# A change to a kernel

A Trainium2 kernel in raw Bass. Each change is traced through the code before it is run; then its result is given, and at the end why.

## The inputs

From the reference program:

~~~python
D_MODEL = 1024
BATCH = 1
SEQ = 256
DEPTH = 2
CHUNK = 64
Q_BLOCK = 128
EPS = 1e-6
POOL_WIDTH = D_MODEL // 4
POOL_WINDOWS = (2, 4, 8, 16)
POOL_GROUPS = len(POOL_WINDOWS)
POOL_GROUP_DIM = POOL_WIDTH // POOL_GROUPS
FOX_HEAD_DIM = 64
FOX_WIDTH = D_MODEL - POOL_WIDTH
FOX_HEADS = FOX_WIDTH // FOX_HEAD_DIM
SB_WIDTH = D_MODEL // 2
SB_HEAD_DIM = 64
SB_HEADS = SB_WIDTH // SB_HEAD_DIM
MLSTM_WIDTH = D_MODEL - SB_WIDTH
MLSTM_HEADS = 4
MLSTM_HEAD_DIM = MLSTM_WIDTH // MLSTM_HEADS
CONV_WIDTH = 4
D_FF = 7 * D_MODEL // 2
N_EXPERTS = 8
TOP_K = 2
EXPERT_ROWS = 128
EVEN_IN = POOL_WIDTH + 3 * FOX_WIDTH + FOX_HEADS
ODD_IN = 3 * SB_WIDTH + 4 * MLSTM_WIDTH + 2 * MLSTM_HEADS
kernel_name = 'hybrid_pool_fox_stickbreak_mlstm_moe_trunk'
F32 = jnp.float32
_drawn_inputs = setup_inputs
def setup_inputs(seed: int = 0) -> dict:
    key = jax.random.key(seed)
    ks = jax.random.split(key, 24)
    n_even = (DEPTH + 1) // 2
    n_odd = DEPTH // 2
    def dense(k, shape, fan_in):
        return jax.random.normal(k, shape, F32) * fan_in ** -0.5
    def gain(k, shape):
        return 1.0 + 0.1 * jax.random.normal(k, shape, F32)
    return {
        'x': jax.random.normal(ks[0], (BATCH, SEQ, D_MODEL), F32),
        'norm_mix_g': gain(ks[1], (DEPTH, D_MODEL)),
        'norm_ffn_g': gain(ks[2], (DEPTH, D_MODEL)),
        'norm_final_g': gain(ks[3], (D_MODEL,)),
        'ev_w_in': dense(ks[4], (n_even, D_MODEL, EVEN_IN), D_MODEL),
        'ev_b_forget': jax.random.uniform(ks[5], (n_even, FOX_HEADS), F32, 1.0, 6.0),
        'ev_pool_w': dense(ks[6], (n_even, POOL_GROUPS, POOL_GROUP_DIM, POOL_GROUP_DIM), POOL_GROUP_DIM),
        'ev_pool_scale': gain(ks[7], (n_even, POOL_WIDTH)),
        'ev_w_out': dense(ks[8], (n_even, D_MODEL, D_MODEL), D_MODEL),
        'ffn_w_gate': dense(ks[9], (n_even, D_MODEL, D_FF), D_MODEL),
        'ffn_w_up': dense(ks[10], (n_even, D_MODEL, D_FF), D_MODEL),
        'ffn_w_down': dense(ks[11], (n_even, D_FF, D_MODEL), D_FF),
        'od_w_in': dense(ks[12], (n_odd, D_MODEL, ODD_IN), D_MODEL),
        'od_b_igate': 0.1 * jax.random.normal(ks[13], (n_odd, MLSTM_HEADS), F32),
        'od_b_fgate': jax.random.uniform(ks[14], (n_odd, MLSTM_HEADS), F32, 3.0, 6.0),
        'od_conv_w': dense(ks[15], (n_odd, CONV_WIDTH, 2 * MLSTM_WIDTH), CONV_WIDTH),
        'od_head_norm_g': gain(ks[16], (n_odd, MLSTM_HEADS, MLSTM_HEAD_DIM)),
        'od_w_out': dense(ks[17], (n_odd, D_MODEL, D_MODEL), D_MODEL),
        'moe_w_router': dense(ks[18], (n_odd, D_MODEL, N_EXPERTS), D_MODEL),
        'moe_w_gate': dense(ks[19], (n_odd, N_EXPERTS, D_MODEL, D_FF), D_MODEL),
        'moe_w_up': dense(ks[20], (n_odd, N_EXPERTS, D_MODEL, D_FF), D_MODEL),
        'moe_w_down': dense(ks[21], (n_odd, N_EXPERTS, D_FF, D_MODEL), D_FF),
    }
def setup_inputs(seed=0):
    import zlib
    import numpy as np
    out = dict(_drawn_inputs(seed))
    spreads = {}
    factors = {'od_b_igate': 200.0}
    for name, (base, spread) in spreads.items():
        noise = np.random.default_rng([zlib.crc32(name.encode()), seed]).standard_normal(out[name].shape)
        drawn = base * np.exp(spread * noise) if base else spread * noise
        out[name] = __import__('jax').numpy.asarray(drawn.astype(out[name].dtype))
    for name, factor in factors.items():
        out[name] = (out[name] * factor).astype(out[name].dtype)
    return out
~~~

## The kernel

This version passes the check below. Parts that the changes do not touch are left out, as marked.

~~~python
from contextlib import ExitStack
import numpy as np
import concourse.bass as bass
from concourse import mybir
F32 = mybir.dt.float32
F32R = mybir.dt.float32r
I32 = mybir.dt.int32
ALU = mybir.AluOpType
ACT = mybir.ActivationFunctionType
AX = mybir.AxisListType.X
P = 128
SEQ = 256
T = SEQ // P
DM = 1024
DK = DM // P
EPS = 1e-6
POOL_WINDOWS = (2, 4, 8, 16)
POOL_W = DM // 4
HD = 64
# ... lines 20 to 22 left out
TAPS = 4
D_FF = 7 * DM // 2
FC = 512
NCH = D_FF // FC
NE = 8
GRP = 32
NG = 3
SLOTS = NG * GRP
NQ = P // GRP
# ... lines 32 to 36 left out
SPLITS = 3
PIECE = DM * SEQ // P
EVEN_PIECES = 10
ODD_PIECES = 14
WO_PIECES = 4
FFN_PIECES = 6 * NCH
N_WO0 = EVEN_PIECES
N_FFN = N_WO0 + WO_PIECES
N_ODD = N_FFN + FFN_PIECES
N_WO1 = N_ODD + ODD_PIECES
N_MOE = N_WO1 + WO_PIECES
assert (N_MOE + RAW_FIRST) % RAW == 0
PARTS = ((0, 2048), (2048, 1536))
WIDTHS = tuple(width // NQ for _, width in PARTS)
DPAIRS = tuple(width // (2 * P) for _, width in PARTS)
RING = 14 * PIECE
FULLS = 23
# ... lines 54 to 59 stand in the diff
C_USTR = 384
# ... lines 61 to 69 left out
V_POOL = 32
# ... lines 71 to 102 left out
    def fill(self, name, bank, signals=1):
        self.count[bank] += 1
        self.signals[bank] += signals
        self.uses[name] = (bank, self.count[bank], self.signals[bank])
# ... lines 107 to 111 left out
EVEN_JOBS = [EVEN_COLUMNS[c] for c in (1, 4, 7, 2, 5, 8, 3, 6, 9, 0)]
ODD_JOBS = [ODD_COLUMNS[c] for c in (0, 2, 4, 1, 3, 5) + tuple(range(6, ODD_PIECES))]
# ... lines 114 to 124 left out
FFN_ORDER = []
# ... lines 126 to 131 left out
    kind, c, h = key
# ... lines 133 to 136 left out
EXPERT_ORDER = [(kind, part, k) for part in range(len(PARTS)) for kind in "gu" for k in range(DK)]
# ... lines 138 to 141 left out
    kind, part, _ = key
    return PIECE if kind == "d" else PARTS[part][1]
def ends_a_product(key):
    kind, part, k = key
# ... lines 146 to 150 left out
    for key in EXPERT_ORDER:
# ... lines 152 to 163 left out
    before = (turn - 1) % TURNS
    return max(i for i, (t, a) in enumerate(PLACES)
               if t == before and a < at + piece_size(EXPERT_ORDER[j]) and a + piece_size(EXPERT_ORDER[i]) > at)
EXPERT_COUNTED = [k for k in EXPERT_ORDER if not ends_a_product(k)]
DN = DM // NQ
DOWN_ORDER = (2, 0, 1)
DOWN_BANKS = {0: 6, 1: 7, 2: 2}
FIRST_ITEMS = NE // 2
GATHERED = FIRST_ITEMS * SLOTS
def plan_banks():
    banks = Banks()
    def norm(j):
        for i in range(4):
            banks.fill(("norm", j, i), i)
# ... lines 178 to 237 left out
    norm(3)
    banks.fill("router_rows", 5)
# ... lines 240 to 246 stand in the diff
    for half in range(2):
        banks.fill(("sgt", half), 7)
# ... lines 249 to 258 left out
def build_trunk(nc, x_d, w, cst_d, out_d):
    uses, bank_fills_per_item, bank_signals_per_item = plan_banks()
    with ExitStack() as ctx:
        def sb(name, shape, dt=F32):
            return ctx.enter_context(nc.sbuf_tensor(name, shape, dt))
        def sem(name):
            return ctx.enter_context(nc.semaphore(name))
# ... lines 266 to 272 left out
        ffn_piece_used = sem("ffn_piece_used")
        expert_full = [sem(f"expert_full{i}") for i in range(FULLS)]
        expert_used = [sem(f"expert_used{q}") for q in range(NQ)]
        def ps(use):
            return bank[uses[use][0]][:, :]
        def filled(use, item=0):
            b, _, n = uses[use]
            return s_filled[b], n + item * bank_signals_per_item[b]
        def drained(use, item=0):
            b, n, _ = uses[use]
            return s_drained[b], n + item * bank_fills_per_item[b]
        def fill_sem(use):
            return s_filled[uses[use][0]]
        def drain_sem(use):
            return s_drained[uses[use][0]]
        def open_bank(pe, use, item=0):
            b, n, _ = uses[use]
            if n > 1:
                pe.wait_ge(s_drained[b], n - 1 + item * bank_fills_per_item[b])
# ... lines 292 to 301 left out
        hn = sb("hn", [P, T, DM])
# ... lines 303 to 306 left out
        g_row = sb("g_row", [P, DM])
# ... lines 308 to 310 left out
        w_small = sb("w_small", [P, DK, S_ALL])
        ws_h = sb("ws_h", [P, DK, S_ALL], F32R)
# ... lines 313 to 321 stand in the diff
        arena_at = nc.sbuf_base - ARENA * 4
# ... lines 323 to 329 stand in the diff
        mq_in = nc.alloc_sbuf_tensor_at("mq_in", [P, 4, SEQ], F32, offset=mix_h_at + 4 * SEQ * 4)
# ... lines 331 to 355 left out
        ml_w = sb_w
# ... lines 357 to 363 stand in the diff
        (fu, fe, flf, fnlf, fcum, fmax, fsum, finv, mu, me, ml_lf, m_rn_f, m_an, m_em, m_den, m_rden, m_ssq, m_inv,
# ... lines 365 to 387 left out
        g_loaded = sem("g_loaded")
# ... lines 389 to 394 left out
        down_begun = sem("down_begun")
# ... lines 396 to 403 stand in the diff
        gated_ready = sem("gated_ready")
        turned_ready = sem("turned_ready")
        ssq_ready = sem("ssq_ready")
        inv_ready = sem("inv_ready")
        rstd_ready = sem("rstd_ready")
        hn_ready = sem("hn_ready")
# ... lines 410 to 453 left out
        def used(n):
# ... lines 455 to 463 left out
            key = FFN_ORDER[n - N_FFN]
# ... lines 465 to 468 left out
        def split_done(n):
            return split_ready, n + 1
        def product(key):
            kind, part, _ = key
# ... lines 473 to 475 left out
        def wait_expert_used(eng, j, item):
            key = EXPERT_ORDER[j]
# ... lines 478 to 484 stand in the diff
            act.wait_ge(*raw_landed(n))
# ... lines 486 to 501 left out
            def done(self, ins):
                self.wait(self.mark(ins))
# ... lines 504 to 524 left out
        def _(sp):
# ... lines 526 to 531 left out
            def ffn_pieces(wg, wu, wd):
                for j, (kind, c, h) in enumerate(FFN_ORDER):
                    if kind == "d":
                        src = columns(wd, 0, 4 * c + 2 * h, 4 * c + 2 * h + 2, DM)
# ... lines 536 to 543 stand in the diff
                dst = ring[:, PLACES[j][1]:PLACES[j][1] + piece_size(EXPERT_ORDER[j])]
                if kind == "d":
                    first = PARTS[part][0] // P + 2 * k
                    return dst.rearrange("p (k f) -> p k f", k=2), columns(wt, 0, first, first + 2, DM)
                return dst.rearrange("p (k f) -> p k f", k=1), columns(wt, PARTS[part][0], k, k + 1, PARTS[part][1])
# ... lines 549 to 556 stand in the diff
            def later_turns(item, expert):
# ... lines 558 to 564 stand in the diff
                sp.dma_start(x[:, t, :], x_d[0, t * P:(t + 1) * P, :]).then_inc(x_loaded, 16)
            sp.dma_start(cst[:, :], cst_d[:, 0:C_BAND]).then_inc(cst_loaded, 16)
            for name, col, width, src_col in (("ev_w_in", S_F, FOX_H, EVEN_PIECES * SEQ),
                                              ("od_w_in", S_M, 2 * ML_H, ODD_PIECES * SEQ),
                                              ("moe_w_router", S_R, NE, 0)):
                sp.dma_start(w_small[:, :, col:col + width], columns(w[name][0], src_col, width=width)).then_inc(
# ... lines 571 to 580 left out
            wt = {kind: expert_weights(kind, 0) for kind in "gu"}
            for j in range(FIRST_TURN):
                if j < RAW:
                    sp.wait_ge(*split_done(N_MOE - RAW + j))
# ... lines 585 to 594 stand in the diff
            for over in range(NOVER):
                with sp.If(n_items > NE + over):
                    first_turn(extra[over], NE + over - 1)
                    later_turns(NE + over, extra[over])
            for t in range(T):
                sp.wait_ge(out_ready, t + 1)
                sp.dma_start(out_d[0, t * P:(t + 1) * P, :], hn[:, t, :]).then_inc(out_done, 16)
            sp.wait_ge(out_done, 16 * T)
        @block.tensor
# ... lines 604 to 619 stand in the diff
                return mm(out, l_low, r_high, start=False, stop=stop)
            def project(stage, n, jobs, base):
                use = (stage, n)
                pe.wait_ge(*split_done(base + n))
                open_bank(pe, use)
                wh, wl = piece(high, base + n, DK), piece(low, base + n, DK)
                for c in range(2):
                    for k in range(DK):
                        out = ps(use)[:, c * SEQ:(c + 1) * SEQ]
                        half = slice(c * P, (c + 1) * P)
                        first, final = k == 0, k == DK - 1
# ... lines 631 to 658 left out
            def output_piece(layer, base, j, tiles=(0, 1)):
                pe.wait_ge(*split_done(base + j))
                wh, wl = piece(high, base + j, 2), piece(low, base + j, 2)
                for n in range(2 * tiles[0], 2 * tiles[-1] + 2):
                    t, cols = n // 2, slice(n % 2 * 512, n % 2 * 512 + 512)
                    use = ("wout", layer, n)
                    if j == 0:
                        open_bank(pe, use)
                    for k in range(2):
                        last = mm3(ps(use), mix_h[:, 2 * j + k, t * P:(t + 1) * P],
                                   mix_l[:, 2 * j + k, t * P:(t + 1) * P], wh[:, k, cols], wl[:, k, cols],
                                   j == 0 and k == 0, j == WO_PIECES - 1 and k == 1)
                    if j == WO_PIECES - 1:
                        last.then_inc(fill_sem(use), 1)
                    elif n == 3:
                        last.then_inc(wo_piece_used, 1)
# ... lines 675 to 732 left out
            for n in range(FOX_AFTER + FOX_H + 2):
# ... lines 734 to 754 left out
                for g2 in range(2):
# ... lines 756 to 766 stand in the diff
                wh, wl = piece(high, n, DK), piece(low, n, DK)
                for j in (2 * h, 2 * h + 1):
# ... lines 769 to 771 left out
                    cols = slice((j % 2) * P, (j % 2 + 1) * P)
                    for k in range(DK):
                        if (g, c, j) == (0, 0, 0) and k % 2 == 0:
                            pe.wait_ge(*drained(("norm", 1, k // 2)))
                        last = mm3(ps(use)[:, g * SEQ:(g + 1) * SEQ], wh[:, k, cols], wl[:, k, cols], ht_h[:, k, :],
                                   ht_l[:, k, :], k == 0, k == DK - 1)
# ... lines 778 to 787 stand in the diff
                    for k in range(2):
                        a = (c % 2) * 4 + 2 * h + k
                        last = mm3(ps(("fdown", q)), f_act_h[:, a, t * P:(t + 1) * P], f_act_l[:, a, t * P:(t + 1) * P],
                                   wh[:, k, cols], wl[:, k, cols], c == 0 and h == 0 and k == 0,
                                   c == NCH - 1 and h == 1 and k == 1)
# ... lines 793 to 804 stand in the diff
                use = ("mrow", h)
# ... lines 806 to 870 left out
            for h in range(ML_H + 1):
# ... lines 872 to 877 left out
                if h:
# ... lines 879 to 883 left out
                    wt = ml_w[:, g % 4, :]
# ... lines 885 to 891 left out
            for h in range(ML_H):
                use = ("ml_t", h)
                open_bank(pe, use)
                for t in range(T):
# ... lines 896 to 905 stand in the diff
            pe.wait_ge(rsel_ready, 1)
# ... lines 907 to 912 left out
            mm(rk[:, 2 * NE:3 * NE], ones, r_sel[:, 1, :], start=False, stop=True).then_inc(fill_sem("rank"), 1)
            def expert_gate_up(j, item):
                key = EXPERT_ORDER[j]
                kind, part, k = key
# ... lines 917 to 929 stand in the diff
                        elif r == NG - 1:
                            ins.then_inc(expert_used[q], 1)
            def expert_down(j, item):
                key = EXPERT_ORDER[j]
                _, part, m = key
                at = PLACES[j][1]
                first = PARTS[part][0] // P + 2 * m
# ... lines 937 to 959 left out
            def gather(half, k):
                use = ("gather", half, k)
                open_bank(pe, use)
                for t in range(T):
                    for part in (hn_h, hn_l):
                        last = mm(ps(use)[:, 0:GATHERED], part[:, t, k * P:(k + 1) * P],
                                  sel_all[:, t, half * GATHERED:(half + 1) * GATHERED],
                                  start=t == 0 and part is hn_h, stop=t == T - 1 and part is hn_l)
                last.then_inc(fill_sem(use), 1)
            def combine(item):
# ... lines 970 to 973 left out
                for t in range(T):
                    for r in range(NG):
                        for q in range(NQ):
# ... lines 977 to 979 left out
                            rows = slice(q * GRP, (q + 1) * GRP)
                            last = mm(ps(use)[:, t * DN:(t + 1) * DN], sgt[rows, r, t * P:(t + 1) * P], y_e[rows, r, :],
                                      start=r == 0, stop=r == NG - 1)
                            if t == T - 1 and r == NG - 1:
                                last.then_inc(fill_sem(use), 1)
# ... lines 985 to 990 stand in the diff
                        if key == ("d", 1, 0):
                            pe.wait_ge(turned_ready, 2 * NG * item + 2 * NG)
                        expert_down(j, item)
                    else:
                        expert_gate_up(j, item)
                    if first and j < DK:
                        gather(1, j)
                    if key == ("g", 0, 1) and not first:
                        combine(item - 1)
                    if key == ("u", 0, 0):
                        pe.wait_ge(sel_ready, item + 1)
                        turned_selection(0, item)
                    if key == ("u", 0, 3):
                        turned_selection(1, item)
            def gather_extra(item):
# ... lines 1006 to 1015 left out
                    last.then_inc(over_gathered, 1)
# ... lines 1017 to 1029 stand in the diff
            with pe.Fori(NE, NITEM) as item:
                with pe.If(n_items > item):
# ... lines 1032 to 1035 left out
        def _(act):
            fn = nc.scalar.activation
# ... lines 1038 to 1041 left out
            def mix_high_part(chunk, use, scale=1.0):
# ... lines 1043 to 1054 stand in the diff
                    fn(ht_h[:, 2 * i:2 * i + 2, :], ps(("norm", j, i)).rearrange("p (k c) -> p k c", k=2),
                       ACT.Copy).then_inc(ht_high, 1)
            def log_of_1_plus_exp(v, ready, n, out_sem):
                act.wait_ge(ready, n)
                steps.done(fn(v, v, ACT.Exp))
                fn(v, v, ACT.Ln, bias=1.0).then_inc(out_sem, 1)
# ... lines 1061 to 1102 left out
                    fn(f_silu[:, j % 2, :], ps(("gu", c, j))[:, 0:SEQ], ACT.Silu).then_inc(fsilu_ready, 1)
# ... lines 1104 to 1153 left out
            for h in range(ML_H + 1):
# ... lines 1155 to 1157 left out
                if h:
                    g = h - 1
                    act.wait_ge(*drained(("ml_n", g)))
                    for t in range(T):
                        fn(sb_l[:, t, 0:P], ml_h[:, t, g * P:(g + 1) * P], ACT.Square,
                           accum_out=m_ssq[:, g, t:t + 1]).then_inc(mh_sq, 1)
                        act.wait_ge(mh_sq, 2 * g + t + 1)
            act.wait_ge(mh_inv, 1)
            fn(m_rstd, m_inv, ACT.Sqrt).then_inc(mh_rstd, 1)
            high_parts(N_WO1 + SPLITS)
            for h in range(ML_H):
                mix_high_part(4 + h, ("ml_t", h), vec[:, V_HEAD + h:V_HEAD + h + 1])
# ... lines 1170 to 1183 stand in the diff
                for r in range(NG):
# ... lines 1185 to 1187 left out
                        act.wait_ge(*drained(("mu", 0, r), item))
                    fn(m_silu[:, r, 0:WIDTHS[part]], ps(use)[:, 0:WIDTHS[part]], ACT.Silu).then_inc(drain_sem(use), 1)
            def expert_item(item, first=False):
                if first:
                    for k in range(DK):
                        gathered_rows(1, k)
                gate_silu(0, item)
                for half in range(2):
                    use = ("sgt", half)
                    act.wait_ge(*filled(use, item))
                    rows = 2 - half
                    fn(sgt[:, 2 * half:2 * half + rows, :],
                       ps(use)[:, 0:rows * SEQ].rearrange("p (r c) -> p r c", r=rows), ACT.Copy).then_inc(
                           drain_sem(use), 1)
                gate_silu(1, item)
                for r in DOWN_ORDER:
                    use = ("md", r)
                    act.wait_ge(*filled(use, item))
# ... lines 1206 to 1226 stand in the diff
            def as_rows(v):
# ... lines 1228 to 1237 left out
            for g in range(4):
                half = slice((g % 2) * HD, (g % 2 + 1) * HD)
# ... lines 1240 to 1259 left out
                mask_diagonals(ml_w[:, h % 4, :], u_inc, mw_masked)
# ... lines 1261 to 1281 stand in the diff
                    dve.wait_ge(ht_high, 4 * j + i + 1)
                    V.tensor_tensor(ht_l[:, 2 * i:2 * i + 2, :], ps(("norm", j, i)).rearrange("p (k c) -> p k c", k=2),
                                    ht_h[:, 2 * i:2 * i + 2, :].bitcast(F32), ALU.subtract).then_inc(
                                        drain_sem(("norm", j, i)), 1)
            def copy_rows(use, width):
                rows = use + "_rows"
# ... lines 1288 to 1292 left out
            def mix_low_part(chunk, use, number, scale=1.0):
                if number:
                    dve.wait_ge(mix_high, number)
                V.scalar_tensor_tensor(mix_l[:, chunk, :], ps(use)[:, 0:SEQ], scale, mix_h[:, chunk, :].bitcast(F32),
                                       ALU.mult, ALU.subtract).then_inc(drain_sem(use), 1)
            def drain_job(stage, jobs, n):
                dve.wait_ge(*filled((stage, n)))
# ... lines 1300 to 1315 stand in the diff
            norm_banks(0)
# ... lines 1317 to 1351 left out
            for n in range(FOX_AFTER + FOX_H + 2):
# ... lines 1353 to 1364 left out
                for g2 in range(2):
                    if h == POOL_STEP + g2:
                        dve.wait_ge(*filled(("pool", g2)))
                        V.tensor_copy(pooled[:, g2, :], ps(("pool", g2))[:, 0:SEQ]).then_inc(
                            drain_sem(("pool", g2)), 1)
                for g2 in range(2):
                    if h == POOL_STEP + g2 + 1:
                        dve.wait_ge(*filled(("poolmix", g2)))
                        scale = vec[:, V_POOL + g2:V_POOL + g2 + 1]
                        steps.done(V.tensor_scalar(mix_h[:, g2, :], ps(("poolmix", g2))[:, 0:SEQ], scale, None,
# ... lines 1375 to 1384 stand in the diff
                    use = ("gu", c, j)
# ... lines 1386 to 1388 left out
                    V.tensor_tensor(f_v[:, j % 2, :], f_silu[:, j % 2, :], ps(use)[:, SEQ:2 * SEQ],
                                    ALU.mult).then_inc(drain_sem(use), 1)
# ... lines 1391 to 1396 left out
            for j in range(SPLITS, FFN_PIECES):
                low_parts(N_FFN + j)
                kind, c, h = FFN_ORDER[j - SPLITS]
                if kind == "u":
                    gated_pair(c, h)
# ... lines 1402 to 1411 stand in the diff
            V.tensor_tensor(mu, ps("mgate")[:, 0:T * 2 * ML_H].rearrange("p (t h) -> p t h", t=T),
                            row_bias(b_mgate, 2 * ML_H), ALU.add).then_inc(drain_sem("mgate"), 1)
            dve.wait_ge(*drained("mgate"))
            V.scalar_tensor_tensor(me, mu[:, :, ML_H:], -1.0, mu[:, :, ML_H:], ALU.mult, ALU.min).then_inc(mu_ready, 1)
# ... lines 1416 to 1519 left out
            for t in range(T):
# ... lines 1521 to 1523 left out
                V.tensor_tensor(ml_h[:, t, :], ml_h[:, t, :], ml_o[:, t, :], ALU.mult).then_inc(md_ready, 1)
# ... lines 1525 to 1531 stand in the diff
                    slot = cst[:, C_IOTA:C_IOTA + SLOTS].rearrange("p (r s) -> p r s", r=NG)
# ... lines 1533 to 1541 left out
            def one_hot_first(half):
                items = slice(half * FIRST_ITEMS, (half + 1) * FIRST_ITEMS)
                for t in range(T):
                    out = sel_all[:, t, half * GATHERED:(half + 1) * GATHERED]
                    V.tensor_tensor(out.rearrange("p (i s) -> p i s", i=FIRST_ITEMS),
# ... lines 1547 to 1554 stand in the diff
                drain_sem("router"), 1)
# ... lines 1556 to 1585 left out
                steps.done(V.tensor_copy(gate_i[:, 0:NE, t], r_gate[:, t, :]))
# ... lines 1587 to 1598 stand in the diff
            steps.done(V.tensor_tensor(r_over, r_over, r_more, ALU.add))
# ... lines 1600 to 1636 left out
            def add_contributions(item):
                for q in range(NQ):
                    use = ("mc", q)
                    cols = x[:, :, q * DN:(q + 1) * DN]
# ... lines 1641 to 1643 left out
            def expert_item(item, first=False):
                if not first:
                    add_contributions(item - 1)
                    for half in range(2):
                        dve.wait_ge(*filled(("sgt", half), item - 1))
# ... lines 1649 to 1682 stand in the diff
            "ev_w_out", "ffn_w_gate", "ffn_w_up", "ffn_w_down", "od_w_in", "od_b_igate", "od_b_fgate", "od_conv_w",
# ... lines 1684 to 1699 left out
~~~

## The check

Each version is built for the chip and then run in the instruction-level simulator with its race detector on. The run must end, and the outputs must be finite and agree with the reference within bounds. A version can fail by a data race, a semaphore race, a deadlock, NaN or inf, wrong values, a read of memory that it has not written, or a refusal by the build. The simulator fills memory that was never written with NaN and refuses most reads of bytes that still belong to an earlier tile.

## Change 1, to the kernel above

~~~diff
--- before.py
+++ after.py
@@ -54,6 +54,7 @@
 MASKED = -1e30
 ARENA = 12288
 S_COLS = 720
+SQUARES_BEFORE = (0, T, 3 * T, 5 * T, 7 * T)
 C_ID = 0
 C_UINC = 128
 C_ONES = 256
@@ -240,7 +241,7 @@
     banks.fill("router", 4)
     banks.fill("rank", 5)
     for k in range(DK):
-        banks.fill(("gather", 0, k), k)
+        banks.fill(("gather", 0, k), NG + k % NG)
     for k in range(DK):
         banks.fill(("gather", 1, k), 6 + k % 2)
     before = list(banks.count), list(banks.signals)
@@ -313,9 +314,10 @@
         ws_l = sb("ws_l", [P, DK, S_ALL], F32R)
         b_fgate = sb("b_fgate", [P, FOX_H])
         b_mgate = sb("b_mgate", [P, 2 * ML_H])
-        ssq = sb("ssq", [P, 5, T])
+        ssq = sb("ssq", [P, 5, T, 2])
         inv_ms = sb("inv_ms", [P, 5, T])
         rstd = sb("rstd", [P, 5, T])
+        unread = sb("unread", [P, T])
         route_i = sb("route_i", [1, 16], I32)
         s_cols = sb("s_cols", [P, S_COLS])
         arena = sb("arena", [P, ARENA])
@@ -323,7 +325,7 @@
         f_act_h = nc.alloc_sbuf_tensor_at("f_act_h", [P, 8, SEQ], F32R, offset=arena_at)
         f_act_l = nc.alloc_sbuf_tensor_at("f_act_l", [P, 8, SEQ], F32R, offset=arena_at + 8 * SEQ * 4)
         sel_all = nc.alloc_sbuf_tensor_at("sel_all", [P, T, NE * SLOTS], F32R,
-                                          offset=arena_at + (NE + 2) * DK * SLOTS * 4)
+                                          offset=arena_at + (NE + 1) * DK * SLOTS * 4)
         expert_rows = nc.alloc_sbuf_tensor_at("expert_rows", [P, 2 * DK * SEQ], F32, offset=ht_at)
         hn_h = ht_h[:, :, :].rearrange("p (t k) c -> p t (k c)", t=T)
         hn_l = ht_l[:, :, :].rearrange("p (t k) c -> p t (k c)", t=T)
@@ -357,7 +359,7 @@
         ml_h = hn[:, :, 0:512]
         ml_o = hn[:, :, 512:1024]
         xg_all, xg, m_act_t, sel, sel_q, sgt = layout(
-            arena, (NE + 1, DK * SLOTS), (DK, SLOTS), (NG, D_FF // P, GRP), (T, SLOTS), (T, NQ * SLOTS), (NG, SEQ))
+            arena, (NE, DK, SLOTS), (DK, SLOTS), (NG, D_FF // P, GRP), (T, SLOTS), (T, NQ * SLOTS), (NG, SEQ))
         assert taken[0] <= ARENA and T * NE * SLOTS <= NG * D_FF // P * GRP
         m_silu, m_act, y_e = layout(expert_rows, (NG, 512), (NG, 512), (NG, DN))
         taken[0] = 0
@@ -396,8 +398,6 @@
         hn_high = sem("hn_high")
         hn_split = sem("hn_split")
         all_sel_ready = sem("all_sel_ready")
-        past_xg_zero = sem("past_xg_zero")
-        xg_ready = sem("xg_ready")
         over_sel_ready = sem("over_sel_ready")
         over_gathered = sem("over_gathered")
         over_xg_ready = sem("over_xg_ready")
@@ -478,7 +478,9 @@
             if ends_a_product(key):
                 eng.wait_ge(*filled(product(key), item))
             else:
-                pieces = nc.sync.snap(len(EXPERT_COUNTED) * item + EXPERT_COUNTED.index(key) + 1)
+                pieces = len(EXPERT_COUNTED) * item + EXPERT_COUNTED.index(key) + 1
+                if not isinstance(item, int):
+                    pieces = nc.sync.snap(pieces)
                 for q in range(NQ):
                     eng.wait_ge(expert_used[q], pieces)
         def make_high(act, n):
@@ -536,8 +538,8 @@
                     else:
                         src = columns(wg if kind == "g" else wu, c * FC + h * SEQ)
                     load(N_FFN + j, src)
-            def expert_weights(kind, expert, after=0):
-                wt = w[{"g": "moe_w_gate", "u": "moe_w_up", "d": "moe_w_down"}[kind]][0][after:]
+            def expert_weights(kind, expert):
+                wt = w[{"g": "moe_w_gate", "u": "moe_w_up", "d": "moe_w_down"}[kind]][0]
                 return wt[bass.ds(expert, 1)].rearrange("o r c -> (o r) c")
             def expert_piece(wt, j):
                 kind, part, k = EXPERT_ORDER[j]
@@ -549,8 +551,8 @@
             def load_expert(wt, j):
                 dst, src = expert_piece(wt[EXPERT_ORDER[j][0]], j)
                 sp.dma_start(dst, src).then_inc(expert_full[j % FULLS], 16)
-            def first_turn(expert, held_by, after=0):
-                wt = {kind: expert_weights(kind, expert, after) for kind in "gu"}
+            def first_turn(expert, held_by):
+                wt = {kind: expert_weights(kind, expert) for kind in "gu"}
                 for j in range(FIRST_TURN):
                     wait_expert_used(sp, held_before(j), held_by)
                     load_expert(wt, j)
@@ -558,7 +560,7 @@
                 wt = {kind: expert_weights(kind, expert) for kind in "gud"}
                 for j in range(FIRST_TURN, EXPERT_PIECES):
                     wait_expert_used(sp, held_before(j), item)
-                    if EXPERT_ORDER[j] == ("d", 0, 0):
+                    if EXPERT_ORDER[j] == ("d", 0, 0) and not isinstance(item, int):
                         sp.sem_inc(down_begun, 1)
                     load_expert(wt, j)
             for t in range(T):
@@ -585,10 +587,10 @@
                 elif j == RAW:
                     sp.wait_ge(*used(N_MOE - 1))
                 load_expert(wt, j)
-            with sp.Fori(0, NE - 1) as item:
+            for item in range(NE):
                 later_turns(item, item)
-                first_turn(item, item, 1)
-            later_turns(NE - 1, NE - 1)
+                if item + 1 < NE:
+                    first_turn(item + 1, item)
             sp.wait_ge(route_ready, 1)
             n_items = sp.value_load(route_i[0:1, 0:1], min_val=NE, max_val=NITEM)
             extra = [sp.value_load(route_i[0:1, 1 + j:2 + j], min_val=0, max_val=NE - 1) for j in range(NOVER)]
@@ -604,16 +606,18 @@
         def _(pe):
             mm = nc.tensor.matmul
             def transposes_of_norm(j):
-                for i in range(4):
-                    open_bank(pe, ("norm", j, i))
-                    for c in range(2):
-                        for t in range(T):
-                            if i == 0 and c == 0:
-                                pe.wait_ge(hn_ready, T * j + t + 1)
+                for t in range(T):
+                    for i in range(4):
+                        if t == 0:
+                            open_bank(pe, ("norm", j, i))
+                        if i % 2 == 0:
+                            pe.wait_ge(hn_ready, 2 * T * j + 2 * t + i // 2 + 1)
+                        for c in range(2):
                             last = nc.tensor.transpose(
                                 ps(("norm", j, i))[:, (c * T + t) * P:(c * T + t + 1) * P],
                                 hn[:, t, (2 * i + c) * P:(2 * i + c + 1) * P], ident)
-                    last.then_inc(fill_sem(("norm", j, i)), 1)
+                        if t == T - 1:
+                            last.then_inc(fill_sem(("norm", j, i)), 1)
             def mm3(out, l_high, l_low, r_high, r_low, start, stop):
                 mm(out, l_high, r_high, start=start, stop=False)
                 mm(out, l_high, r_low, start=False, stop=False)
@@ -756,11 +760,13 @@
                     if h == POOL_STEP + g2 + 1:
                         pe.wait_ge(*drained(("pool", g2)))
                         pool_mix(g2)
-            for j in range(WO_PIECES - 1):
+            for j in range(WO_PIECES - 2):
                 output_piece(0, N_WO0, j, (1,))
             for g in range(FOX_H // 2 - 2, FOX_H // 2):
                 pe.wait_ge(*drained(("fox_o", g)))
-            output_piece(0, N_WO0, WO_PIECES - 1)
+            output_piece(0, N_WO0, WO_PIECES - 1, (0,))
+            for j in range(WO_PIECES - 2, WO_PIECES):
+                output_piece(0, N_WO0, j, (1,))
             transposes_of_norm(1)
             def ffn_gate_up(n, kind, c, h):
                 g = 0 if kind == "g" else 1
@@ -778,10 +784,10 @@
                     if g:
                         last.then_inc(fill_sem(use), 1)
                 return last
-            def ffn_down(n, c, h):
+            def ffn_down(n, c, h, quarters=range(4)):
                 wh, wl = piece(high, n, 2), piece(low, n, 2)
                 pe.wait_ge(fact_ready, 4 * c + 2 * h + 2)
-                for q in range(4):
+                for q in quarters:
                     t, cols = q // 2, slice(q % 2 * 512, q % 2 * 512 + 512)
                     if c == 0 and h == 0:
                         open_bank(pe, ("fdown", q))
@@ -793,12 +799,18 @@
                     if c == NCH - 1 and h == 1:
                         last.then_inc(fill_sem(("fdown", q)), 1)
                 return last
-            for j, key in enumerate(FFN_ORDER):
+            for j, key in enumerate(FFN_ORDER[:-2]):
                 kind, c, h = key
                 pe.wait_ge(*split_done(N_FFN + j))
                 last = ffn_down(N_FFN + j, c, h) if kind == "d" else ffn_gate_up(N_FFN + j, kind, c, h)
                 if key in FFN_COUNTED:
                     last.then_inc(ffn_piece_used, 1)
+            for t in range(T):
+                for j in range(FFN_PIECES - 2, FFN_PIECES):
+                    pe.wait_ge(*split_done(N_FFN + j))
+                    last = ffn_down(N_FFN + j, *FFN_ORDER[j][1:], range(2 * t, 2 * t + 2))
+                    if t == T - 1 and j == FFN_PIECES - 2:
+                        last.then_inc(ffn_piece_used, 1)
             transposes_of_norm(2)
             small_projection("mgate", S_M, 2 * ML_H, 2)
             def gate_rows(h):
@@ -896,10 +908,11 @@
                     pe.wait_ge(md_ready, t + 1)
                     last = nc.tensor.transpose(ps(use)[:, t * P:(t + 1) * P], ml_h[:, t, h * P:(h + 1) * P], ident)
                 last.then_inc(fill_sem(use), 1)
-            for j in range(2, WO_PIECES):
-                for h in (2 * j - 4, 2 * j - 3):
-                    pe.wait_ge(*drained(("ml_t", h)))
-                output_piece(1, N_WO1, j)
+            for t in range(T):
+                for j in range(2, WO_PIECES):
+                    for h in (2 * j - 4, 2 * j - 3):
+                        pe.wait_ge(*drained(("ml_t", h)))
+                    output_piece(1, N_WO1, j, (t,))
             transposes_of_norm(3)
             small_projection("router", S_R, NE, 3)
             small_columns("router", NE)
@@ -917,13 +930,14 @@
                 width = WIDTHS[part]
                 at = PLACES[j][1]
                 weights = ring[:, at:at + NQ * width].rearrange("p (b q i) -> p q b i", q=NQ, i=GRP)
+                rows = xg_all[:, item, :, :] if isinstance(item, int) else xg
                 pe.wait_ge(*expert_landed(j, item))
                 for r in range(NG):
                     use = ("m" + kind, part, r)
                     if k == 0:
                         open_bank(pe, use, item)
                     for q in range(NQ):
-                        ins = mm(ps(use)[q * GRP:(q + 1) * GRP, 0:width], xg[:, k, r * GRP:(r + 1) * GRP],
+                        ins = mm(ps(use)[q * GRP:(q + 1) * GRP, 0:width], rows[:, k, r * GRP:(r + 1) * GRP],
                                  weights[:, q, :, :], start=k == 0, stop=k == DK - 1)
                         if k == DK - 1:
                             ins.then_inc(fill_sem(use), 1)
@@ -985,6 +999,10 @@
             def expert_item(item, first=False):
                 for j, key in enumerate(EXPERT_ORDER):
                     kind, part, k = key
+                    if first and j < DK:
+                        if k + 2 < DK:
+                            gather(0, k + 2)
+                        pe.wait_ge(*drained(("gather", 0, k)))
                     if kind == "d":
                         if key == ("d", 0, 0):
                             pe.wait_ge(turned_ready, 2 * NG * item + NG)
@@ -1017,13 +1035,13 @@
                 pe.wait_ge(over_xg_ready, 2 * (item - NE) + 2)
             pe.wait_ge(hn_split, 1)
             pe.wait_ge(all_sel_ready, T)
-            for k in range(DK):
+            for k in range(2):
                 gather(0, k)
             pe.wait_ge(all_sel_ready, 2 * T)
-            pe.wait_ge(xg_ready, 1)
             expert_item(0, True)
-            with pe.Fori(1, NE) as item:
-                pe.wait_ge(xg_ready, item + 1)
+            for k in range(DK):
+                pe.wait_ge(*drained(("gather", 1, k)))
+            for item in range(1, NE):
                 expert_item(item)
             pe.wait_ge(route_ready, 1)
             n_items = pe.value_load(route_i[0:1, 0:1], min_val=NE, max_val=NITEM)
@@ -1043,12 +1061,19 @@
                 act.wait_ge(*filled(use))
                 fn(mix_h[:, chunk, :], ps(use)[:, 0:SEQ], ACT.Copy, scale=scale).then_inc(mix_high, 1)
             def squares(j, added=None):
+                if added is not None:
+                    fn(unread[:, :], inv_ms[:, j - 1, :], ACT.Sqrt)
                 for t in range(T):
-                    for n in (2 * t, 2 * t + 1) if added else ():
-                        act.wait_ge(*drained(added + (n,)))
-                    fn(hn[:, t, :], x[:, t, :], ACT.Square, accum_out=ssq[:, j, t:t + 1]).then_inc(ssq_ready, 1)
-                act.wait_ge(inv_ready, j + 1)
-                fn(rstd[:, j, :], inv_ms[:, j, :], ACT.Sqrt).then_inc(rstd_ready, 1)
+                    if added is None:
+                        fn(hn[:, t, :], x[:, t, :], ACT.Square, accum_out=ssq[:, j, t, 0:1]).then_inc(ssq_ready, 1)
+                    else:
+                        for half in range(2):
+                            act.wait_ge(*drained(added + (2 * t + half,)))
+                            cols = slice(half * 512, half * 512 + 512)
+                            fn(hn[:, t, cols], x[:, t, cols], ACT.Square,
+                               accum_out=ssq[:, j, t, half:half + 1]).then_inc(ssq_ready, 1)
+                    act.wait_ge(inv_ready, T * j + t + 1)
+                    fn(rstd[:, j, t:t + 1], inv_ms[:, j, t:t + 1], ACT.Sqrt, scale=float(DM)).then_inc(rstd_ready, 1)
             def norm_banks(j):
                 for i in range(4):
                     act.wait_ge(*filled(("norm", j, i)))
@@ -1170,14 +1195,14 @@
             squares(3, ("wout", 1))
             norm_banks(3)
             act.wait_ge(*filled("router_rows"))
-            act.wait_ge(hn_ready, T * 4)
+            act.wait_ge(hn_ready, 2 * T * 4)
             fn(hn_h, hn[:, :, :], ACT.Copy).then_inc(hn_high, 1)
             act.wait_ge(r_in, 1)
             fn(r_e, r_e, ACT.Exp).then_inc(r_exp, 1)
             def gathered_rows(half, k):
                 use = ("gather", half, k)
                 act.wait_ge(*filled(use))
-                fn(xg_all[:, half * FIRST_ITEMS:(half + 1) * FIRST_ITEMS, k * SLOTS:(k + 1) * SLOTS],
+                fn(xg_all[:, half * FIRST_ITEMS:(half + 1) * FIRST_ITEMS, k, :],
                    ps(use)[:, 0:GATHERED].rearrange("p (i s) -> p i s", i=FIRST_ITEMS), ACT.Copy).then_inc(
                        drain_sem(use), 1)
             def gate_silu(part, item):
@@ -1206,21 +1231,21 @@
                     fn(y_e[:, r, :], ps(use)[:, 0:DN], ACT.Copy).then_inc(drain_sem(use), 1)
             for k in range(0, DK, 2):
                 gathered_rows(0, k)
-            expert_item(0, True)
-            with act.Fori(1, NE) as item:
-                expert_item(item)
+            for item in range(NE):
+                expert_item(item, item == 0)
             act.wait_ge(route_ready, 1)
             n_items = act.value_load(route_i[0:1, 0:1], min_val=NE, max_val=NITEM)
             with act.Fori(NE, NITEM) as item:
                 with act.If(n_items > item):
                     expert_item(item)
+            fn(unread[:, :], inv_ms[:, 3, :], ACT.Sqrt)
             act.wait_ge(experts_done, 1)
             squares(4)
         @block.gpsimd
         def _(pool):
             def load_gain(j, src):
                 if j:
-                    pool.wait_ge(hn_ready, T * j)
+                    pool.wait_ge(hn_ready, 2 * T * j)
                 pool.dma_start(g_row[:, :], src.partition_broadcast(P)).then_inc(g_loaded, 16)
             load_gain(0, w["norm_mix_g"][0])
             nc.gpsimd.memset(pool_w, 0.0).then_inc(pool_w_zero, 1)
@@ -1261,21 +1286,26 @@
             load_gain(4, w["norm_final_g"])
             pool.wait_ge(hn_high, 1)
             nc.gpsimd.tensor_tensor(hn_l, hn[:, :, :], hn_h.bitcast(F32), ALU.subtract).then_inc(hn_split, 1)
-            nc.gpsimd.memset(xg_all[:, NE, :], 0.0).then_inc(past_xg_zero, 1)
         @block.vector
         def _(dve):
             V = nc.vector
             steps = Steps(dve, dve_step)
-            def norm_scale(j):
-                dve.wait_ge(ssq_ready, T * (j + 1))
-                steps.done(V.tensor_scalar(inv_ms[:, j, :], ssq[:, j, :], 1.0 / DM, EPS, ALU.mult, ALU.add))
-                V.reciprocal(inv_ms[:, j, :], inv_ms[:, j, :]).then_inc(inv_ready, 1)
-                dve.wait_ge(rstd_ready, j + 1)
+            def norm_factor(j, t):
+                if j in (0, 4):
+                    dve.wait_ge(ssq_ready, SQUARES_BEFORE[j] + t + 1)
+                    steps.done(V.tensor_scalar(inv_ms[:, j, t:t + 1], ssq[:, j, t, 0:1], DM * EPS, None, ALU.add))
+                else:
+                    dve.wait_ge(ssq_ready, SQUARES_BEFORE[j] + 2 * t + 2)
+                    steps.done(V.tensor_scalar(inv_ms[:, j, t:t + 1], ssq[:, j, t, 0:1], ssq[:, j, t, 1:2], DM * EPS,
+                                               ALU.add, ALU.add))
+                V.reciprocal(inv_ms[:, j, t:t + 1], inv_ms[:, j, t:t + 1]).then_inc(inv_ready, 1)
+                dve.wait_ge(rstd_ready, T * j + t + 1)
+            def norm_rows(j, t):
+                norm_factor(j, t)
                 dve.wait_ge(g_loaded, 16 * (j + 1))
-                if j == 4:
-                    return
-                for t in range(T):
-                    V.scalar_tensor_tensor(hn[:, t, :], x[:, t, :], rstd[:, j, t:t + 1], g_row[:, :], ALU.mult,
+                for half in range(2):
+                    cols = slice(half * 512, half * 512 + 512)
+                    V.scalar_tensor_tensor(hn[:, t, cols], x[:, t, cols], rstd[:, j, t:t + 1], g_row[:, cols], ALU.mult,
                                            ALU.mult).then_inc(hn_ready, 1)
             def norm_banks(j):
                 for i in range(4):
@@ -1300,16 +1330,20 @@
                 dst, scale, shape = job_target(jobs[n])
                 V.tensor_scalar(dst, shape(ps((stage, n))), scale, None, ALU.mult).then_inc(
                     drain_sem((stage, n)), 1)
-            def add_to_x(names):
-                for n, use in enumerate(names):
-                    t, nh = n // 2, n % 2
-                    quarter = x[:, t, nh * 512:(nh + 1) * 512]
-                    dve.wait_ge(*filled(use))
-                    V.tensor_tensor(quarter, quarter, ps(use), ALU.add).then_inc(drain_sem(use), 1)
+            def add_and_norm(j, added):
+                for t in range(T):
+                    for nh in range(2):
+                        use = added + (2 * t + nh,)
+                        quarter = x[:, t, nh * 512:(nh + 1) * 512]
+                        dve.wait_ge(*filled(use))
+                        V.tensor_tensor(quarter, quarter, ps(use), ALU.add).then_inc(drain_sem(use), 1)
+                    norm_rows(j, t)
+                norm_banks(j)
             def row_bias(b, n):
                 return b[:, None, :].to_broadcast([P, T, n])
             dve.wait_ge(x_loaded, 32)
-            norm_scale(0)
+            for t in range(T):
+                norm_rows(0, t)
             dve.wait_ge(ws_high, 1)
             V.tensor_tensor(ws_l[:, :, :], w_small[:, :, :], ws_h[:, :, :].bitcast(F32), ALU.subtract).then_inc(
                 ws_ready, 1)
@@ -1375,10 +1409,8 @@
                                                    ALU.mult))
                         mix_low_part(g2, ("poolmix", g2), 0, scale)
             low_parts(N_WO0 + SPLITS)
-            add_to_x([("wout", 0, n) for n in range(4)])
             low_parts(N_FFN)
-            norm_scale(1)
-            norm_banks(1)
+            add_and_norm(1, ("wout", 0))
             low_parts(N_FFN + 1, 2)
             def gated_pair(c, h):
                 for j in (2 * h, 2 * h + 1):
@@ -1402,10 +1434,8 @@
                 kind, c, h = FFN_ORDER[j - SPLITS - 1] if j > SPLITS else ("", 0, 0)
                 if kind == "u":
                     act_low_pair(c, h)
-            add_to_x([("fdown", n) for n in range(4)])
             low_parts(N_ODD)
-            norm_scale(2)
-            norm_banks(2)
+            add_and_norm(2, ("fdown",))
             copy_rows("mgate", 2 * ML_H)
             low_parts(N_ODD + 1, 2)
             dve.wait_ge(*filled("mgate"))
@@ -1525,7 +1555,6 @@
             low_parts(N_WO1 + SPLITS)
             for h in range(ML_H):
                 mix_low_part(4 + h, ("ml_t", h), FOX_H // 2 + SB_H // 2 + h + 1, vec[:, V_HEAD + h:V_HEAD + h + 1])
-            add_to_x([("wout", 1, n) for n in range(4)])
             def one_hot(item):
                 for t in range(T):
                     pos = pos_i[:, bass.ds(item, 1), t]
@@ -1547,8 +1576,7 @@
                                     cst[:, None, C_IOTA:C_IOTA + SLOTS].to_broadcast([P, FIRST_ITEMS, SLOTS]),
                                     r_pos[:, t, items, None].to_broadcast([P, FIRST_ITEMS, SLOTS]),
                                     ALU.is_equal).then_inc(all_sel_ready, 1)
-            norm_scale(3)
-            norm_banks(3)
+            add_and_norm(3, ("wout", 1))
             copy_rows("router", NE)
             dve.wait_ge(*filled("router"))
             V.tensor_copy(r_log, ps("router")[:, 0:T * NE].rearrange("p (t e) -> p t e", t=T)).then_inc(
@@ -1587,12 +1615,9 @@
             for k in range(1, DK, 2):
                 use = ("gather", 0, k)
                 dve.wait_ge(*filled(use))
-                V.tensor_copy(xg_all[:, 0:FIRST_ITEMS, k * SLOTS:(k + 1) * SLOTS],
+                V.tensor_copy(xg_all[:, 0:FIRST_ITEMS, k, :],
                               ps(use)[:, 0:GATHERED].rearrange("p (i s) -> p i s", i=FIRST_ITEMS)).then_inc(
                                   drain_sem(use), 1)
-            for k in range(DK):
-                dve.wait_ge(*drained(("gather", 0, k)))
-            V.tensor_copy(xg.rearrange("p k s -> p (k s)"), xg_all[:, 0, :]).then_inc(xg_ready, 1)
             dve.wait_ge(all_sel_ready, 2 * T)
             V.tensor_scalar(r_over, r_cnt[:, 0, :], SLOTS + 0.5, None, ALU.is_gt)
             steps.done(V.tensor_scalar(r_more, r_cnt[:, 0, :], 2 * SLOTS + 0.5, None, ALU.is_gt))
@@ -1649,34 +1674,24 @@
                 one_hot(item)
                 gated(0, item)
                 gated(1, item)
-            def next_rows(item, first=False):
-                if first:
-                    for k in range(DK):
-                        dve.wait_ge(*drained(("gather", 1, k)))
-                    dve.wait_ge(past_xg_zero, 1)
-                V.tensor_copy(xg.rearrange("p k s -> p (k s)"), xg_all[:, bass.ds(item + 1, 1), :].rearrange(
-                    "p o c -> p (o c)")).then_inc(xg_ready, 1)
             def rows_extra(item):
                 one_hot_extra(item)
                 for half in range(2):
                     dve.wait_ge(over_gathered, 2 * (item - NE) + half + 1)
                     V.tensor_copy(xg[:, 4 * half:4 * half + 4, :],
                                   bank[7][:, 0:4 * SLOTS].rearrange("p (k s) -> p k s", k=4)).then_inc(over_xg_ready, 1)
-            expert_item(0, True)
-            next_rows(0, True)
-            with dve.Fori(1, NE) as item:
-                expert_item(item)
-                next_rows(item)
+            for item in range(NE):
+                expert_item(item, item == 0)
             n_items = dve.value_load(route_i[0:1, 0:1], min_val=NE, max_val=NITEM)
-            dve.wait_ge(xg_ready, NE + 1)
             with dve.Fori(NE, NITEM) as item:
                 with dve.If(n_items > item):
                     rows_extra(item)
                     expert_item(item)
             add_contributions(n_items - 1)
             V.memset(r_max, 0.0).then_inc(experts_done, 1)
-            norm_scale(4)
+            dve.wait_ge(g_loaded, 16 * 5)
             for t in range(T):
+                norm_factor(4, t)
                 V.scalar_tensor_tensor(hn[:, t, :], x[:, t, :], rstd[:, 4, t:t + 1], g_row[:, :], ALU.mult,
                                        ALU.mult).then_inc(out_ready, 1)
 _WEIGHTS = ["norm_mix_g", "norm_ffn_g", "norm_final_g", "ev_w_in", "ev_b_forget", "ev_pool_w", "ev_pool_scale",
~~~

### Trace

1. Hunks in order.
- `SQUARES_BEFORE` is added.
- `("gather", 0, k)` moves from bank k to bank `NG + k % NG`.
- `ssq` gains a last axis of 2, and `unread` is new.
- `sel_all` moves down one row block. `xg_all` becomes (NE, DK, SLOTS).
- `past_xg_zero` and `xg_ready` go.
- `wait_expert_used`, `expert_weights`, `first_turn` and `later_turns` take integer items, and the SP Fori is unrolled.
- PE `transposes_of_norm` runs t outermost on `hn_ready` counts of halves.
- Output pieces of layers 0 and 1 and the last two FFN pieces run tile by tile.
- `expert_gate_up` reads `xg_all[:, item]`.
- PE `expert_item` interleaves `gather(0, k + 2)` with waits on drains. Only two gathers come before it.
- ACT `squares` works in halves, per t. Its item loop is unrolled.
- Pool waits use `2 * T * j`, and the zero memset goes.
- DVE gains `norm_factor`, `norm_rows` and `add_and_norm`. `low_parts(N_FFN)` and `low_parts(N_ODD)` move before the adds, and `next_rows` goes.

2. Norm counts. T = 2. `ssq_ready` gets 2 for j=0 and 4 each for j=1..3, so the totals before each j are 0, 2, 6, 10, 14. This equals `(0, T, 3 * T, 5 * T, 7 * T)`. `inv_ready` and `rstd_ready` get one per t, and the waits are `T * j + t + 1`. `hn_ready` gets 4 per j. PE waits `4j + 2t + i//2 + 1`; for i=0,1 the columns read are 0..511, which is half 0. ACT's `2 * T * 4` = 16 is reached at j=3. The counts agree.

3. Norm arithmetic. `inv_ms` = 1/(sum + DM·EPS), and the Sqrt has scale DM, giving 1/sqrt(mean + EPS). The two-half form adds `ssq[..., 1:2]` as an fp32 pointer scalar, which is legal for the Vector engine. `unread` reads `inv_ms[:, j - 1, :]`, which ACT has already waited for through `inv_ready` in the previous norm. Values hold.

4. Does moving `low_parts(N_FFN)` before the add block? It needs ACT's high part. In the old order it already preceded `norm_scale(1)`, whose `inv_ready` ACT's `squares(1)` awaits, so ACT must make that high part before `squares(1)`. With SPLITS = 3, slot reuse appears to need the use of piece N_WO0+1, and PE signals it in `for j in range(WO_PIECES - 2)`, before any dependence on the adds. No cycle is visible; the slot formula itself is left out.

5. Output pieces. Layer 0 runs pieces 0,1 tile 1, then piece 3 tile 0, then pieces 2,3 tile 1. `wo_piece_used` still rises for j = 0, 1, 2 in order at n == 3. Piece 3 needs the slot of piece 0, already signalled. The last FFN pair finishes q 0,1 with `stop` on h == 1, then q 2,3, and `ffn_piece_used` rises once, at t=1. `FFN_COUNTED` is left out, but the form fits one counted piece and one that ends a product.

6. Could `transposes_of_norm` block with t outermost? At t=0 it opens all four banks, which needs earlier drains. `add_and_norm` performs its t=1 adds without waiting for PE transposes, as `norm_banks` comes after both tiles. This closes.

7. Does PE's `all_sel_ready >= 2 * T` before `expert_item(0, True)` come too early, with only two gathers issued? DVE's own later `dve.wait_ge(all_sel_ready, 2 * T)` requires `one_hot_first(1)` before it, and nothing but the gather drains stands between `gate_i` and that wait. So `one_hot_first(1)` precedes DVE's gather loop, and PE gets past.

8. PE's first item by hand. EXPERT_ORDER begins with ("g", 0, 0..7), so j = k for j < 8. Each turn runs: `gather(0, k + 2)`, wait `drained(("gather", 0, k))`, `expert_gate_up`, `gather(1, j)`.
- Before: gather(0,0) in bank 3, gather(0,1) in bank 4.
- j=0: gather(0,2) in bank 5, wait for the drain of (0,0), product, gather(1,0) in bank 6.
- j=1: gather(0,3) in bank 3, wait (0,1), product, gather(1,1) in bank 7.
- j=2: gather(0,4) in bank 4, wait (0,2), product, gather(1,2) in bank 6 again, since `6 + k % 2` = 6.

9. What does gather(1,2) wait for? `open_bank` waits `s_drained[b] >= n - 1`. In bank 6, `("gather", 1, 0)` is the fill just before `("gather", 1, 2)`, so its drain must have been counted. That drain comes only from ACT's `gathered_rows(1, 0)`. Other drains of bank 6 in the item (`md`) come after the PE work of this item.

10. Where is ACT? Its printed order is `for k in range(0, DK, 2): gathered_rows(0, k)`, so k = 0, 2, 4, 6, and only then `expert_item(0, True)`, which calls `gathered_rows(1, 0)` onwards. ACT drains (0,0), (0,2) and (0,4), the last issued at j=2. It then stands at `act.wait_ge(*filled(("gather", 0, 6)))`.

11. Who fills gather(0,6)? PE does, when k + 2 = 6, thus at j=4. PE is still at the end of j=2, inside `open_bank` for gather(1,2). PE waits for ACT to drain gather(1,0), and ACT waits for PE to fill gather(0,6). Each engine's queue issues in order, and a semaphore wait blocks what stands behind it. Can DVE break the circle? Its loop takes k = 1, 3, 5, 7 of half 0 only. It drains (0,1) and (0,3), then waits for (0,5), which PE issues at j=3. DVE is stuck too and never touches half 1.

12. Was the old order free of this? PE issued all eight gather(0,k) before `expert_item`, so ACT could finish half 0 before any gather(1,k) needed draining. The new interleave removed that while ACT's order stayed. The cycle belongs to the change.

13. Remaining places, briefly. `xg_all` now has 8 rows, and `xg` directly follows at NE·DK·SLOTS, so `sel_all` at (NE+1) rows starts at `m_act_t`, consistent with the layout. The removed `xg_ready` wait is replaced for half 0 by the per-k drains, and for half 1 by the waits after item 0. Integer items in `wait_expert_used` skip `snap`. `down_begun` is now raised only for extra items; no wait on it is printed.

14. Weighing. The norm and tile reordering traces clean. The wait cycle in the first expert item depends on no timing: bank 6's second use at j=2 needs an ACT drain queued behind a fill that PE issues at j=4. PE, ACT and DVE are expected to stop there on every schedule, with no output, before any later hazard is met. The forecast is a deadlock.

Verdict before the run: it deadlocks (chance of passing: 3 in 100).

### Result

The version deadlocked.

~~~text
DeadlockException: Deadlock detected!
simulate(): machine quiescent with 45 timeline(s) still parked — deadlock:
  core 0 I-15704: parked on SemWait { wait: SyncWait { sync_type: semaphore, id: 103, ant_name: Some("filled3"), wait_mode: sem_ge_imm, wait_value: Some(27), wait_reg: None }, receive_overhead_ns: 8 }
  core 0 I-16992: parked on SemWait { wait: SyncWait { sync_type: semaphore, id: 105, ant_name: Some("filled5"), wait_mode: sem_ge_imm, wait_value: Some(15), wait_reg: None }, receive_overhead_ns: 7 }
[cut]
~~~

## Trying a fix

Steps 9 to 11 found it. The wait on `filled3` for 27 fits ACT at `("gather", 0, 6)`; the wait on `filled5` for 15 fits DVE at `("gather", 0, 5)`. The rest of the message is cut. ACT must drain in the order in which PE now fills.

~~~diff
--- before.py
+++ after.py
@@ -1213,8 +1213,5 @@
                         act.wait_ge(*drained(("mu", 0, r), item))
                     fn(m_silu[:, r, 0:WIDTHS[part]], ps(use)[:, 0:WIDTHS[part]], ACT.Silu).then_inc(drain_sem(use), 1)
-            def expert_item(item, first=False):
-                if first:
-                    for k in range(DK):
-                        gathered_rows(1, k)
+            def expert_item(item):
                 gate_silu(0, item)
                 for half in range(2):
@@ -1230,8 +1227,11 @@
                     act.wait_ge(*filled(use, item))
                     fn(y_e[:, r, :], ps(use)[:, 0:DN], ACT.Copy).then_inc(drain_sem(use), 1)
-            for k in range(0, DK, 2):
-                gathered_rows(0, k)
+            gathered_rows(0, 0)
+            for k in range(DK):
+                if k % 2 == 0 and k + 2 < DK:
+                    gathered_rows(0, k + 2)
+                gathered_rows(1, k)
             for item in range(NE):
-                expert_item(item, item == 0)
+                expert_item(item)
             act.wait_ge(route_ready, 1)
             n_items = act.value_load(route_i[0:1, 0:1], min_val=NE, max_val=NITEM)
~~~

ACT now takes (0,0), (0,2), (1,0), (1,1), (0,4), (1,2), (1,3), (0,6), then (1,4) to (1,7), which is PE's fill order without DVE's share. Each gather drain that PE waits for from ACT then stands only behind waits for fills that PE has already issued. No count changes, and `gate_silu(0, 0)` still follows `gathered_rows(1, 7)`, so `m_silu` overwrites the `hn_h` bytes only after the last gather. The untested expert items remain the risk. Chance of passing: 77 in 100.

The patched version passed the check.

The run confirms that the new ACT order removes the deadlock, and that no later hazard fails the check; the patched version was not run on a chip. The patch cures the fault and keeps all of the change, PE's interleave included. It gives up only ACT's freedom to finish the even `gathered_rows(0, k)` before any of half 1. Dropping the parameter `first` from ACT's `expert_item` changes nothing else.

## Why change 1 failed

The rule comes from the code: a wait holds back what follows it on its engine, so a drain that PE waits for must not stand behind a wait for a fill that PE issues only after that wait of its own. Before the change, all of half 0 was filled ahead of half 1, so ACT's order was safe. These are the kernel's own semaphores, and the Trainium skill's page on debugging hangs names an unsatisfiable set of waits as a cause, so a chip would hang too (not run).

The trace in hindsight. The trace's forecast was right. Steps 8 to 11 decided it. One side remark is false: step 13 says `down_begun` is now raised only for extra items, but `later_turns(NE + over, extra[over])` passes a Python integer too, so `not isinstance(item, int)` is never true in the printed calls and `sp.sem_inc(down_begun, 1)` is never emitted. Step 4 left the slot formula open, and step 5 took `FFN_COUNTED` and the slot of piece 0 from left-out lines; the deadlock needs none of them. The pass does not show that the missing increment is harmless in extra items, since the printed text does not show whether any extra item ran.

Parked waits on banks 3 and 5 do not by themselves prove step 7's inference that PE got past `all_sel_ready`, since a PE stopped there would leave ACT at (0,2), bank 5, and DVE at (0,3), bank 3. The patched version keeps that wait and changes only ACT's order, which bears the inference out. It also keeps the norm and tile reordering, so none of that fails the check.

To carry over. When a change reorders a producer's fills, list each consumer's drains in queue order. Check that each of the producer's waits for a drain, at a bank reuse or elsewhere, can be met when nothing behind that wait has been issued, counting what the drain's predecessors on its queue need.
